# A change to a kernel

A Trainium2 kernel in raw Bass. Each change is traced through the code before it is run; then its result is given, and at the end why.

## The inputs

From the reference program:

~~~python
D_MODEL = 1024
BATCH = 1
SEQ = 512
DEPTH = 1
N_HEADS = 8
HEAD_DIM = 64
ATTN_WIDTH = N_HEADS * HEAD_DIM
IDX_HEADS = 4
IDX_DIM = 64
TOPK_MAX = 256
Q_BLOCK = 128
POOL_WINDOWS = (2, 4, 8, 16)
POOL_GROUPS = 4
POOL_GROUP_DIM = 128
POOL_WIDTH = POOL_GROUPS * POOL_GROUP_DIM
D_FF = 2816
CONV_WIDTH = 3
EPS = 1e-6
N_MOD = 6
IN_SIZES = (ATTN_WIDTH, ATTN_WIDTH, ATTN_WIDTH,
            IDX_HEADS * IDX_DIM, IDX_DIM, IDX_HEADS,
            POOL_WIDTH,
            D_MODEL, D_MODEL)
IN_TOTAL = sum(IN_SIZES)
kernel_name = "hybrid_dsa_pool_convffn_block"
_drawn_inputs = setup_inputs
def setup_inputs(seed: int = 0) -> dict:
    key = jax.random.key(seed)
    ks = jax.random.split(key, 20)
    f = jnp.float32
    D = D_MODEL
    nrm = lambda k, shape, fan: jax.random.normal(k, shape, f) * (fan ** -0.5)
    return {
        "x": jax.random.normal(ks[0], (BATCH, SEQ, D), f),
        "c": jax.random.normal(ks[1], (BATCH, D), f),
        "w_ada": nrm(ks[2], (DEPTH, D, N_MOD * D), D) * 0.5,
        "b_ada": jax.random.normal(ks[3], (DEPTH, N_MOD * D), f) * 0.02,
        "norm1_g": 1.0 + 0.05 * jax.random.normal(ks[4], (DEPTH, D), f),
        "w_in": nrm(ks[5], (DEPTH, D, IN_TOTAL), D),
        "q_norm_g": 1.0 + 0.05 * jax.random.normal(ks[6], (DEPTH, HEAD_DIM), f),
        "k_norm_g": 1.0 + 0.05 * jax.random.normal(ks[7], (DEPTH, HEAD_DIM), f),
        "w_attn_br": nrm(ks[8], (DEPTH, ATTN_WIDTH, D), ATTN_WIDTH),
        "w_pool_grp": nrm(ks[9], (DEPTH, POOL_GROUPS, POOL_GROUP_DIM, POOL_GROUP_DIM), POOL_GROUP_DIM),
        "pool_scale": 1.0 + 0.1 * jax.random.normal(ks[10], (DEPTH, POOL_WIDTH), f),
        "w_pool_br": nrm(ks[11], (DEPTH, POOL_WIDTH, D), POOL_WIDTH),
        "w_out": nrm(ks[12], (DEPTH, D, D), D),
        "norm2_g": 1.0 + 0.05 * jax.random.normal(ks[13], (DEPTH, D), f),
        "w_up": nrm(ks[14], (DEPTH, D, 2 * D_FF), D),
        "conv_w": nrm(ks[15], (DEPTH, CONV_WIDTH, 2 * D_FF), CONV_WIDTH),
        "conv_b": jax.random.normal(ks[16], (DEPTH, 2 * D_FF), f) * 0.02,
        "w_down": nrm(ks[17], (DEPTH, D_FF, D), D_FF),
    }
def setup_inputs(seed=0):
    import zlib
    import numpy as np
    out = dict(_drawn_inputs(seed))
    spreads = {}
    factors = {'norm1_g': 3.005,
     'q_norm_g': 8.0,
     'k_norm_g': 8.0,
     'pool_scale': 3.569,
     'norm2_g': 3.736,
     'conv_b': 8.0}
    for name, (base, spread) in spreads.items():
        noise = np.random.default_rng([zlib.crc32(name.encode()), seed]).standard_normal(out[name].shape)
        drawn = base * np.exp(spread * noise) if base else spread * noise
        out[name] = __import__('jax').numpy.asarray(drawn.astype(out[name].dtype))
    for name, factor in factors.items():
        out[name] = (out[name] * factor).astype(out[name].dtype)
    return out
~~~

## The kernel

This version passes the check below. Parts that the changes do not touch are left out, as marked.

~~~python
from contextlib import ExitStack
import concourse.bass as bass
from concourse import mybir
F32 = mybir.dt.float32
F32R = mybir.dt.float32r
ALU = mybir.AluOpType
ACT = mybir.ActivationFunctionType
AX_X = mybir.AxisListType.X
P = 128
S, D, FF = 512, 1024, 2816
H, HD = 8, 64
IH = 4
# ... lines 13 to 15 left out
NT = S // P
KD = D // P
# ... lines 18 to 20 left out
PAD = 16
WU = KD * P
# ... lines 23 to 41 left out
FILLERS = tuple((kind, m + n) for kind, m in (("gp", 2), ("pb", 0), ("gp", 4), ("pb", 2), ("gp", 6), ("pb", 4),
# ... lines 43 to 51 stand in the diff
THREE = ((0, 0), (0, 1), (1, 0))
HALVES = (slice(0, S // 2), slice(S // 2, S))
# ... lines 54 to 63 left out
SOURCES = {
# ... lines 65 to 68 left out
class Schedule:
# ... lines 70 to 74 left out
        self.item_of = []
        self.unit = {}
        self.chunk = {}
        self.bank = []
# ... lines 79 to 81 left out
        self.before = []
# ... lines 83 to 99 left out
    def first(self):
        for q in range(KQ):
            self.items.append(("first", "in", (C_Q, C_QI), 2 * q, 2 * q + 2, 1))
            self.last_use.append(None)
            for r in range(2):
                self.units.append((1, r, KS))
                self.house()
# ... lines 107 to 113 stand in the diff
        for part in range((k1 - k0) // 2):
            self.units.append((2, part, S))
            self.house(home and home(k0 // 2 + part))
# ... lines 117 to 119 left out
    def opens(self, name, drain, at=None):
        n = len(self.chunk)
        if at is None:
            banks = NBANK - 1 if name in FILLERS else NBANK
            at = self.ring = (self.ring + 1) % banks
        self.before.append(max((k for k in range(n) if self.bank[k] == at), default=None))
        self.bank.append(at)
        self.chunk[name] = n
        self.drains.append(drain)
    def product(self, kind, m):
# ... lines 130 to 136 left out
        w, c0, nk, drain, together = SOURCES[kind]
# ... lines 138 to 159 left out
        for k0 in range(0, KD, 4):
# ... lines 161 to 170 left out
        for k0 in range(0, KF, 4):
# ... lines 172 to 175 left out
def build_layer(nc, x, c, w_ada, b_ada, norm1_g, w_in, q_norm_g, k_norm_g, w_attn_br, w_pool_grp, pool_scale,
                w_pool_br, w_out, norm2_g, w_up, conv_w, conv_b, w_down, out):
    sch = schedule()
# ... lines 179 to 183 left out
    ada = w_ada[0].rearrange("(k p) n -> p k n", p=P)
# ... lines 185 to 192 left out
    with ExitStack() as ctx:
        at = [nc.sbuf_base + (-nc.sbuf_base) % 32]
# ... lines 195 to 206 left out
        ones = place("ones", [P, P], F32)
# ... lines 208 to 225 left out
        hT = place("hT", [P, 2, KD, S], F32R)
# ... lines 227 to 229 left out
        def arena(name, shape, dt, kb):
            return place(name, shape, dt, base + int(kb * K1))
# ... lines 232 to 254 left out
        work = arena("work", [P, NPAIRS - P], F32, 97.5)
# ... lines 256 to 262 stand in the diff
        ypool = arena("ypool", [P, KD, S], F32, 64)
# ... lines 264 to 266 left out
        macc = arena("macc", [P, D], F32, 103)
        eps = arena("eps", [P, 1], F32, 107)
        gate_row = arena("gate_row", [P, D], F32, 97)
        own = [arena(f"own{n}", [P, 2, WU], F32R, (0, 8, 64, 72)[n]) for n in range(NT)]
# ... lines 271 to 273 left out
        xs = arena("xs", [P, 2, D], F32, 48)
        full = arena("full", [P, 2, KD, P], F32, 56)
# ... lines 276 to 282 stand in the diff
        ya = arena("ya", [P, 2, S], F32, 88)
        yb = arena("yb", [P, 2, S], F32, 92)
        ost = arena("ost", [P, NT, S], F32, 88)
        banks = [ctx.enter_context(nc.psum_tensor(f"bank{n}", [P, S], F32)) for n in range(8)]
        SC, PT, OB = banks[3:5], banks[5:7], banks[7]
        HEADS = (OB, banks[2])
# ... lines 289 to 300 stand in the diff
        stage_in = [sem(f"stage_in{n}") for n in range(NSTAGE)]
# ... lines 302 to 307 left out
        used = sem("used")
# ... lines 309 to 322 left out
        sums_ok = sem("sums_ok")
        mod_sum = sem("mod_sum")
# ... lines 325 to 327 left out
        mod_col = sem("mod_col")
        mod_ok = sem("mod_ok")
# ... lines 330 to 351 left out
        v_ok = sem("v_ok")
# ... lines 353 to 355 left out
        p_ok = sem("p_ok")
# ... lines 357 to 370 left out
        m_hi = sem("m_hi")
        m_lo = sem("m_lo")
        gate_sum = sem("gate_sum")
        gate_ok = sem("gate_ok")
# ... lines 375 to 393 left out
        class Progress:
            def __init__(self, eng, step):
                self.eng, self.step, self.n, self.last = eng, step, {}, None
            def did(self, ins, signal=None):
                signal = self.step if signal is None else signal
# ... lines 399 to 402 left out
            def settle(self, mark=None):
                signal, n = mark or self.last
                self.eng.wait_ge(signal, n)
        def bank(name):
            return banks[sch.bank[sch.chunk[name]]]
# ... lines 408 to 414 left out
        def await_drained(eng, name):
            who, n = drained_count[sch.chunk[name]]
            eng.wait_ge(drained[who], n)
        def await_bank(eng, name):
            before = sch.before[sch.chunk[name]]
            if before is not None:
                who, n = drained_count[before]
                eng.wait_ge(drained[who], n)
# ... lines 423 to 429 left out
        def unit_source(n):
            nk, part, columns = sch.units[n]
# ... lines 432 to 443 left out
        def unit_split(n, part):
            nk, _, columns = sch.units[n]
# ... lines 446 to 452 left out
        def _(sp):
            def load_item(n):
# ... lines 455 to 458 left out
                kind, w, columns, k0, k1, chunks = item
                if kind == "first":
                    for c0, wide, c in FIRST_COLUMNS:
                        sp.dma_start(slot[:, 0:2 * KS].rearrange("p (k n) -> p k n", n=KS)[:, :, c:c + wide],
                                     weights[w][:, k0:k1, c0:c0 + wide]).then_inc(stage_in[n % NSTAGE], 16)
                    return
                if len(columns) == 2:
                    for part, c0 in enumerate(columns):
                        sp.dma_start(slot[:, part * WU:(part + 1) * WU].rearrange("p (k n) -> p k n", n=P),
                                     weights[w][:, k0:k1, c0:c0 + P]).then_inc(stage_in[n % NSTAGE], 16)
# ... lines 469 to 471 left out
                sp.dma_start(slot[:, 0:(k1 - k0) * wide].rearrange("p (k n) -> p k n", n=wide),
                             weights[w][:, k0:k1, c0:c0 + wide]).then_inc(stage_in[n % NSTAGE], 16)
# ... lines 474 to 480 left out
            def load_last(q):
                sp.dma_start(ada_last[q][:, :, :], ada[:, 2 * q:2 * q + 2, 5 * D:6 * D]
# ... lines 483 to 495 stand in the diff
                if n == KQ + 4:
                    sp.wait_ge(sums_ok, KQ - 1)
                    sp.dma_start(wgrp[:, :, :], w_pool_grp[0].rearrange("g c d -> c g d")).then_inc(wgrp_in, 16)
                if item[:3] == ("w", "up", (3 * P, FF + 3 * P)):
                    sp.wait_ge(x2_ok, 2 * NT)
                    sp.dma_start(gate_row[:, :], b_ada[0:1, 5 * D:6 * D].to_broadcast([P, D])).then_inc(gate_in, 16)
# ... lines 502 to 511 stand in the diff
                sp.dma_start(out[0, t * P:(t + 1) * P, half * S:(half + 1) * S], ost[:, t, :]).then_inc(stored[t], 16)
            for t in range(NT):
                sp.wait_ge(stored[t], 32)
        @block.gpsimd
        def _(pool):
# ... lines 517 to 519 left out
            pool.memset(ones[:, :], 1.0).then_inc(consts, 1)
# ... lines 521 to 539 left out
            def low_parts(upto):
                while summed[0] < upto:
                    n = summed[0]
                    pool.wait_ge(high, n + 1)
                    if unit_before(n) is not None:
                        pool.wait_ge(used, unit_before(n) + 1)
                    pool.tensor_tensor(unit_split(n, 1), unit_source(n), unit_split(n, 0).bitcast(F32),
                                       ALU.subtract).then_inc(low, 1)
                    summed[0] += 1
# ... lines 549 to 556 stand in the diff
                src, have = u[g % 2], 1
# ... lines 558 to 564 stand in the diff
                    if last:
# ... lines 566 to 569 left out
                    src, have = dst, 2 * have
# ... lines 571 to 603 left out
        def _(act):
            me = Progress(act, act_step)
            made = [0]
            def high_parts(upto):
                while made[0] < min(upto, len(sch.units)):
                    n = made[0]
                    if sch.item_of[n] is None:
                        act.wait_ge(wgrp_in, 16)
                    else:
                        await_item(act, sch.item_of[n])
                    if unit_before(n) is not None:
                        act.wait_ge(used, unit_before(n) + 1)
                        act.wait_ge(low, unit_before(n) + 1)
                    me.did(act.activation(unit_split(n, 0), unit_source(n), ACT.Copy), high)
                    made[0] += 1
# ... lines 619 to 646 left out
            for q in range(KQ):
                act.wait_ge(sums_ok, q + 1)
                me.did(act.activation(rowsum[:, :], OB[:, :], ACT.Copy), row_ok)
                high_parts(2 * q + 1)
                for k in (2 * q, 2 * q + 1):
                    act.wait_ge(n_ok, k + 1)
                    me.did(act.activation(hT[:, 0, k, :], full1[:, k % 2, :], ACT.Copy), h_hi)
                high_parts(2 * q + 2)
            high_parts(KD + 1)
# ... lines 656 to 662 stand in the diff
            me.did(act.activation(kiT[0:HD, 0, :], b[0:HD, :], ACT.Copy), part_hi)
# ... lines 664 to 679 left out
            def relus(upto):
                while relued[0] < upto:
                    index_relu(relued[0])
                    relued[0] += 1
# ... lines 684 to 688 left out
            def v_raw(m):
                chunk(("v", m))
                if m >= 2:
                    act.wait_ge(v_t, m - 1)
                me.did(act.activation(vraw[:, m % 2, :], bank(("v", m))[:, :], ACT.Copy), drained["act"])
            def mixed(g):
                name = ("mg", g)
                chunk(name)
                me.did(act.activation(mix[:, 0, g, :], bank(name)[:, :], ACT.Copy,
                                      scale=vec[:, V_POOL + g:V_POOL + g + 1]), part_hi)
            def k_spread(m):
                src = stat[:, 2, :].rearrange("p (t h) -> p t h", h=2 * H)[:, :, H + 2 * m:H + 2 * m + 2]
# ... lines 701 to 707 left out
            def u_raw(g):
                chunk(("u", g))
                if g >= 2:
                    act.wait_ge(p_ok, g - 1)
                me.did(act.activation(u[g % 2][:, PAD:PAD + S], bank(("u", g))[:, :], ACT.Copy), drained["act"])
            def pooled_high(g):
                act.wait_ge(p_ok, g + 1)
                if g >= 2:
                    act.wait_ge(used, sch.unit["mg", g - 2] + 1)
# ... lines 717 to 721 left out
            def pool_gate(m):
                chunk(("gp", m))
# ... lines 724 to 738 stand in the diff
# ... lines 739 to 814 left out
            def load_mid(n):
                if n == 0:
                    act.wait_ge(exp_ok, STEPS)
                if n == 1:
# ... lines 819 to 825 stand in the diff
                me.did(act.activation(merged[:, 0, m, :], msum[:, m % 2, :], ACT.Copy, scale=0.5), m_hi)
            load_mid(0)
            act.dma_start(gate_row[:, :], b_ada[0:1, 2 * D:3 * D].to_broadcast([P, D])).then_inc(gate_in, 16)
            load_mid(1)
            for m in range(0, KD, 2):
# ... lines 831 to 836 left out
# ... lines 837 to 843 stand in the diff
# ... lines 844 to 892 left out
            for m in range(KF):
# ... lines 894 to 899 left out
                await_drained(act, ("ua", m))
                me.did(act.activation(ya[:, m % 2, :], ya[:, m % 2, :], ACT.Silu), silu_ok)
            gu_high(KF - 1)
            for n in range(sch.unit["down", 0, 0], len(sch.units)):
                act.wait_ge(used, n + 1)
                high_parts(n + 1 + NRING)
        @block.vector
        def _(dve):
# ... lines 908 to 910 left out
            def vectors():
# ... lines 912 to 915 left out
                me.settle()
                me.did(dve.tensor_scalar(qgain[:, :], vec[:, V_Q:V_Q + 1], HD ** -0.5, None, ALU.mult), vecs)
                dve.wait_ge(consts, 13)
# ... lines 919 to 942 stand in the diff
                else:
                    dve.wait_ge(mod_sum, KD * ROW_TURN[j] + k)
                    me.did(dve.scalar_tensor_tensor(out=acc[:, :], in0=row, scalar=csil[:, k:k + 1],
                                                    in1=acc[:, :], op0=ALU.mult, op1=ALU.add), mod_sum)
            def mod_rows(j, q):
# ... lines 948 to 955 stand in the diff
                    me.settle()
                    me.did(dve.scalar_tensor_tensor(out=gs[:, 1, :], in0=mod[:, j * KD:(j + 1) * KD], scalar=1.0,
                                                    in1=vec[:, V_NORM2:V_NORM2 + KD], op0=ALU.add, op1=ALU.mult),
                           gain_ok)
# ... lines 960 to 967 left out
            def low_parts(upto):
                while lowered[0] < upto:
                    n = lowered[0]
                    dve.wait_ge(high, n + 1)
                    if unit_before(n) is not None:
                        dve.wait_ge(used, unit_before(n) + 1)
# ... lines 974 to 1004 left out
            for q in range(KQ):
# ... lines 1006 to 1013 left out
# ... lines 1014 to 1019 stand in the diff
# ... lines 1020 to 1025 left out
            def query_low(n):
                dve.wait_ge(part_hi, 4 + n + 1)
                me.did(dve.scalar_tensor_tensor(out=qT[:, 1, n, :], in0=bank(("q", n))[:, :], scalar=qgain[:, 0:1],
# ... lines 1029 to 1035 stand in the diff
                return tensor[:, offset(i) - P:offset(i + 1) - P]
            def index_sum(n):
                i, h = n // IH + 1, n % IH
                acc = row_of(iscore, i)
                dve.wait_ge(i_relu, n + 1)
                me.settle()
                w = wi[:, i * IH + h:i * IH + h + 1]
                r = relu[:, n % 2, 0:(i + 1) * P]
                if h == 0:
                    me.did(dve.tensor_scalar(acc, r, w, None, ALU.mult), i_sum)
                else:
                    me.did(dve.scalar_tensor_tensor(out=acc, in0=r, scalar=w, in1=acc, op0=ALU.mult, op1=ALU.add),
                           i_sum)
                if h == IH - 1:
                    me.settle()
                    me.did(dve.tensor_tensor(acc[:, i * P:], acc[:, i * P:], cap[:, :], ALU.min))
            rounds = [0]
            def top_rounds(n):
                for _ in range(n):
                    src = work if rounds[0] else iscore
                    me.settle()
                    found = [me.did(dve.max(top8[:, i, :], row_of(src, i))) for i in range(1, NT)]
                    for i in range(1, NT):
                        me.settle(found[i - 1])
# ... lines 1060 to 1071 stand in the diff
                                                scalar=vec[:, V_POOL + g:V_POOL + g + 1],
                                                in1=mix[:, 0, g, :].bitcast(F32),
# ... lines 1074 to 1080 stand in the diff
                me.did(dve.scalar_tensor_tensor(out=mean[:, window - 1:], in0=src[:, PAD + window - 1:],
                                                scalar=1.0 / window, in1=own[:, PAD + window - 1:],
                                                op0=ALU.mult, op1=ALU.subtract))
                me.did(dve.tensor_tensor(mean[:, 0:window - 1], src[:, PAD:PAD + window - 1], invn[:, 0:window - 1],
                                         ALU.mult))
                me.settle()
                me.did(dve.tensor_tensor(mean[:, 0:window - 1], mean[:, 0:window - 1], own[:, PAD:PAD + window - 1],
                                         ALU.subtract), p_ok)
            def k_normed(m):
# ... lines 1090 to 1106 stand in the diff
                me.did(dve.tensor_scalar(dsel[:, offset(i):offset(i + 1)], row_of(work, i), TAKEN_BELOW, BIG,
# ... lines 1108 to 1126 left out
            for t in range(SLOTS):
# ... lines 1128 to 1149 left out
                if t and filler(t - 1)[1] == "low" and filler(t - 1)[0][0] == "pb":
# ... lines 1151 to 1153 left out
                    dve.wait_ge(drained["act"], drained_count[sch.chunk["gp", m]][1])
# ... lines 1155 to 1166 stand in the diff
                                                in1=merged[:, 0, m, :].bitcast(F32), op0=ALU.mult, op1=ALU.subtract),
                       m_lo)
# ... lines 1169 to 1176 stand in the diff
                await_chunk(dve, ("ab", m))
                dve.wait_ge(drained["act"], drained_count[sch.chunk["ga", m]][1])
                if m >= 2:
                    dve.wait_ge(m_lo, m - 1)
                me.did(dve.scalar_tensor_tensor(out=msum[:, m % 2, :], in0=tga[:, m % 4, :], scalar=1.0,
                                                in1=bank(("ab", m))[:, :], op0=ALU.add, op1=ALU.mult), drained["dve"])
# ... lines 1183 to 1188 stand in the diff
                cols = slice(half * S, (half + 1) * S)
# ... lines 1190 to 1194 left out
            def wo_residual(half, t):
                cols = slice(half * S, (half + 1) * S)
                if t == NT - 1:
                    done, waits = used, sch.unit["out", half, NT - 1] + 1
# ... lines 1199 to 1223 left out
            token_sum(0)
# ... lines 1225 to 1230 stand in the diff
                token_inverse(t)
# ... lines 1232 to 1265 left out
            for half in range(2):
                for t in range(NT):
                    if t == NT - 1:
                        done, waits = used, sch.unit["down", half, KF // 2 - 1] + 1
# ... lines 1270 to 1275 left out
        def _(pe):
            def high_products(n, out_bank, rhs, tokens=slice(0, S), blocks=None):
                hi = unit_split(n, 0)
                pe.wait_ge(high, n + 1)
                for k in blocks or range(sch.units[n][0]):
# ... lines 1281 to 1291 stand in the diff
                        mm.then_inc(signal, 1)
            def tile_products(n, out_bank, rows_of, t, k0, first, last):
# ... lines 1294 to 1301 left out
            def product(name, rhs):
                await_bank(pe, name)
# ... lines 1304 to 1340 left out
            def first_products(k, made, part, a, names=FIRST, start=False, stop=False):
                pe.wait_ge(made, k + 1)
                pe.wait_ge((high, low)[a], k + 1)
                for name in names:
                    at = FIRST_AT[FIRST.index(name)]
# ... lines 1346 to 1352 left out
            for k in range(KD - 1):
# ... lines 1354 to 1357 left out
                first_products(k, h_hi, 0, 1).then_inc(used, 1)
                if k % 2 == 0 and k < KD - 2:
                    first_sums(k // 2 + 1)
            for name in FIRST:
                first_products(KD - 1, h_hi, 0, 0, (name,))
                first_products(KD - 1, h_lo, 1, 0, (name,))
                first_products(KD - 1, h_hi, 0, 1, (name,), stop=True).then_inc(used if name == FIRST[-1] else first_ok, 1)
# ... lines 1365 to 1377 stand in the diff
            def wi_turn():
                pe.wait_ge(wi_row, 1)
                for t in range(NT):
                    mm = pe.transpose(OB[:, WC + t * IH:WC + (t + 1) * IH], wiT[0:IH, t * P:(t + 1) * P],
                                      ident[0:IH, 0:IH])
                mm.then_inc(wi_t, 1)
# ... lines 1384 to 1390 stand in the diff
                    for e in range(2):
                        r = slice(e * HD, (e + 1) * HD)
                        mm = pe.matmul(SC[e][:, 0:(i + 1) * P], qiT[r, a, h // 2, i * P:(i + 1) * P],
                                       kiT[r, b, 0:(i + 1) * P], start=(a, b) == (0, 0), stop=a == 1)
                        if a == 1:
                            mm.then_inc(i_dot, 1)
            def squares(n):
                pe.wait_ge(sq_ok, n + 1)
                if n == 0:
                    pe.wait_ge(wi_ok, 1)
                for t in range(NT):
                    mm = pe.matmul(OB[:, t * 2 * H + 2 * n:t * 2 * H + 2 * n + 2], sq[:, n % 2, t * P:(t + 1) * P],
                                   halves[:, :], start=True, stop=True)
                mm.then_inc(sq_used, 1)
            def v_turn(m):
# ... lines 1406 to 1411 stand in the diff
            def k_turn(m):
# ... lines 1413 to 1418 stand in the diff
            def group(g):
# ... lines 1420 to 1447 stand in the diff
            v_turn(2)
            product(("u", 0), hT)
# ... lines 1450 to 1455 stand in the diff
                product(("k", m), hT)
                squares(KA + m - 1)
            await_bank(pe, ("gp", 0))
# ... lines 1459 to 1464 left out
            await_bank(pe, ("gp", 1))
# ... lines 1466 to 1469 left out
            for t in range(SLOTS - 1):
# ... lines 1471 to 1496 left out
                if filler(t) and t < STEPS + 3:
                    name, part = filler(t)
                    if part == "high":
# ... lines 1500 to 1507 stand in the diff
                    pe.wait_ge(pt_ok, t - 3)
                    if t - 5 == 2 * NT:
                        who, n = drained_count[max(k for k in range(sch.chunk[FILLERS[0]]) if sch.bank[k] == 2)]
# ... lines 1511 to 1518 stand in the diff
                                           vS[:, j, h + e, :], pT[:, (t - 5 + e) % 3, j * P:(j + 1) * P],
# ... lines 1520 to 1522 left out
            low_products(sch.unit[FILLERS[-1]], bank(FILLERS[-1]), hT)
            pe.wait_ge(head_lo, KA)
# ... lines 1525 to 1532 stand in the diff
            def await_tile_bank(name):
                await_bank(pe, name)
                if name == ("wo", 1, 2):
                    pe.wait_ge(gate_ok, 2)
                if name[0] == "dn" and sch.bank[sch.chunk[name]] in (5, 6):
                    pe.wait_ge(gate_ok, 4)
            def x2_turn(t):
                if t == 0:
                    for n in (1, 2):
                        await_drained(pe, ("wo", 0, n))
# ... lines 1543 to 1548 stand in the diff
                    pe.wait_ge(xs_ok, 2 * t + half + 1)
# ... lines 1550 to 1553 left out
            for pair in range(NT):
                pe.wait_ge(m_lo, 2 * pair + 2)
                for t in range(NT):
# ... lines 1557 to 1561 left out
                    if t == NT - 1:
                        mm.then_inc(used, 1)
                    elif pair == NT - 1:
                        mm.then_inc(wo_done, 1)
                if pair == NT - 2:
                    await_bank(pe, ("wo", 1, 2))
                    gate_sums(2, 0)
            for t in range(NT):
                name = ("wo", 1, t)
                await_tile_bank(name)
                for pair in range(NT):
                    mm = tile_products(sch.unit["out", 1, pair], bank(name), merged, t, 2 * pair, pair == 0,
                                       pair == NT - 1)
                    if t == NT - 1:
                        mm.then_inc(used, 1)
                    elif pair == NT - 1:
# ... lines 1578 to 1583 stand in the diff
            for half in range(2):
                pe.wait_ge(h2_lo, NT * (half + 1))
                for n, name in enumerate(firsts):
                    if half == 0:
                        await_bank(pe, name)
# ... lines 1589 to 1613 left out
def kernel(**inputs):
# ... lines 1615 to 1620 left out
    for name in _INS:
        a = _np.ascontiguousarray(inputs[name])
        arrays[f"in_{name}_dram"] = a
        args.append(nc.dram_tensor(f"in_{name}_dram", a.shape, _mybir.dt.from_np(a.dtype), kind="ExternalInput").ap())
    for i, (shape, dtype) in enumerate(_OUTS):
        dt = _mybir.dt.from_np(_np.dtype(dtype))
        args.append(nc.dram_tensor(f"out_{i}_dram", shape, dt, kind="ExternalOutput").ap())
# ... lines 1628 to 1631 left out
~~~

## The check

Each version is built for the chip and then run in the instruction-level simulator with its race detector on. The run must end, and the outputs must be finite and agree with the reference within bounds. A version can fail by a data race, a semaphore race, a deadlock, NaN or inf, wrong values, a read of memory that it has not written, or a refusal by the build. The simulator fills memory that was never written with NaN and refuses most reads of bytes that still belong to an earlier tile.

## Change 1, to the kernel above

~~~diff
--- before.py
+++ after.py
@@ -43,9 +43,11 @@
                                               ("pb", 6), ("ga", 0), ("ga", 2)) for n in range(2))
 MC, WC = 480, NT * 2 * H
 ROW_LOADS = 11
-ROW_TURN = {3: 0, 4: 1, 2: 2, 5: 3}
+ROW_TURN = {3: 0, 2: 1, 4: 2, 5: 3}
+COLUMN_TURN = {3: 0, 4: 1}
 FIRST = (("qi", 0), ("qi", 1), ("kw", 0), ("q", 0), ("q", 1), ("q", 2), ("q", 3))
 FIRST_AT = (512, 640, 768, 0, 128, 256, 384)
+FIRST_BANK = (3, 4, 0, 1, 2, 5, 6)
 FIRST_COLUMNS = ((C_Q, 512, 0), (C_QI, 384, 512))
 KS = 896
 KQ = KD // 2
@@ -107,7 +109,7 @@
                 self.item_of.append(q)
                 self.last_use[q] = ("unit", len(self.units))
         for at, name in enumerate(FIRST):
-            self.opens(name, "dve", at)
+            self.opens(name, "dve", FIRST_BANK[at])
         self.ring = NBANK - 1
     def block_rows(self, w, k0, k1, half, home=None):
         item = self.stage(w, (half * S,), k0, k1, NT)
@@ -256,7 +258,8 @@
         relu = arena("relu", [P, 2, S], F32, 102)
         kroot = arena("kroot", [P, KA, S], F32, 16)
         u = [arena(f"u{n}", [P, PAD + S], F32, 64 + 2.0625 * n) for n in range(2)]
-        wsum = [arena(f"wsum{n}", [P, PAD + S], F32, 68.125 + 2.0625 * n) for n in range(2)]
+        wsum = [[arena(f"wsum{g}_{n}", [P, PAD + S], F32, (68.125, 16)[g] + 2.0625 * n) for n in range(2)]
+                for g in range(2)]
         pmean = [arena(f"pmean{n}", [P, S], F32, 72.25 + 2 * n) for n in range(2)]
         pooled = [arena(f"pooled{n}", [P, 2, S], F32R, (103, 80)[n]) for n in range(2)]
         mix = arena("mix", [P, 2, KA, S], F32R, 48)
@@ -276,7 +279,9 @@
         merged = arena("merged", [P, 2, KD, S], F32R, 16)
         tga = arena("tga", [P, 4, S], F32, 48)
         msum = arena("msum", [P, 2, S], F32, 84)
-        ada_row = [arena(f"ada_row{n}", [P, D], F32, (40, 44)[n]) for n in range(2)]
+        ada_row = [arena(f"ada_row{n}", [P, D], F32, 16 + 4 * n) for n in range(KD)]
+        macc_rows = arena("macc_rows", [P, D], F32, 50)
+        macc_gain = arena("macc_gain", [P, D], F32, 84)
         ada_mid = [arena(f"ada_mid{n}", [P, 2, D], F32, (88, 56)[n]) for n in range(2)]
         ada_last = [arena(f"ada_last{q}", [P, 2, D], F32, (20, 28, 36, 72)[q]) for q in range(KD // 2)]
         guT = arena("guT", [P, 2, KF, S], F32R, 0)
@@ -289,12 +294,16 @@
         TURN = ((SC[1], PT[0]), (PT[1], OB))
         def gate_banks(n):
             return PT if n else (OB, banks[sch.bank[sch.chunk["wo", 1, 2]]])
+        def accumulator(j):
+            return {3: macc_rows, 4: macc_gain}.get(j, macc)
+        def column_bank(j):
+            return {3: PT[0], 4: OB}[j]
         def sem(name):
             return ctx.enter_context(nc.semaphore(name))
         rows_in = sem("rows_in")
         x_in = [sem(f"x_in{t}") for t in range(NT)]
         wgrp_in = sem("wgrp_in")
-        ada_row_in = [sem(f"ada_row_in{n}") for n in range(2)]
+        ada_row_in = [sem(f"ada_row_in{n}") for n in range(KD)]
         ada_mid_in = [sem(f"ada_mid_in{n}") for n in range(2)]
         ada_last_in = [sem(f"ada_last_in{q}") for q in range(KD // 2)]
         ada_in = [[sem(f"ada_in{q}_{half}") for half in range(2)] for q in range(KQ)]
@@ -483,13 +492,10 @@
                              ).then_inc(ada_last_in[q], 16)
             for t in range(NT):
                 sp.dma_start(xtok[:, t, :], x[0, t * P:(t + 1) * P, :]).then_inc(x_in[t], 16)
-            def load_row(r):
-                if r >= 2:
-                    sp.wait_ge(mod_sum, KD * ROW_TURN[3] + r - 1)
-                j, k = 3 + r // KD, r % KD
-                sp.dma_start(ada_row[r % 2][:, :], ada[:, k, j * D:(j + 1) * D]).then_inc(ada_row_in[r % 2], 16)
-            rows_after = sorted({sch.item_of[sch.unit[name]] for name in FILLERS})
-            rows_after.append(rows_after[-1] + 1)
+            def load_row(k):
+                if k % 4 == 0:
+                    sp.wait_ge(sums_ok, k // 4 + 1)
+                sp.dma_start(ada_row[k][:, :], ada[:, k, 3 * D:4 * D]).then_inc(ada_row_in[k], 16)
             for n, item in enumerate(sch.items):
                 if n < KQ:
                     load_first(n)
@@ -502,10 +508,9 @@
                     for q in range(KD // 2):
                         load_last(q)
                 load_item(n)
-                if n in rows_after:
-                    i = rows_after.index(n)
-                    load_row(2 * i)
-                    load_row(2 * i + 1)
+                if n == KQ - 1:
+                    for k in range(KD):
+                        load_row(k)
             for n in range(2 * NT):
                 half, t = divmod(n, NT)
                 sp.wait_ge(out_ok, n + 1)
@@ -549,8 +554,10 @@
             adds = [0]
             def window_sums(g):
                 pool.wait_ge(drained["act"], drained_count[sch.chunk["u", g]][1])
-                if g:
-                    pool.wait_ge(p_ok, g)
+                if g == 1:
+                    pool.wait_ge(mod_sum, KD)
+                if g >= 2:
+                    pool.wait_ge(p_ok, g - 1)
                 if g < 2:
                     pool.memset(u[g][:, 0:PAD], 0.0).then_inc(pad_ok, 1)
                     pool.wait_ge(pad_ok, g + 1)
@@ -558,7 +565,7 @@
                 while have < WINDOWS[g]:
                     if have > 1:
                         pool.wait_ge(w_step, adds[0])
-                    dst = wsum[0] if src is not wsum[0] else wsum[1]
+                    dst = wsum[g % 2][0] if src is not wsum[g % 2][0] else wsum[g % 2][1]
                     last = 2 * have == WINDOWS[g]
                     ins = pool.tensor_tensor(dst[:, 2 * have - 1:], src[:, 2 * have - 1:],
                                              src[:, have - 1:PAD + S - have], ALU.add)
@@ -656,7 +663,6 @@
             for m in range(2):
                 await_chunk(act, ("qi", m))
                 me.did(act.activation(qiT[:, 0, m, :], bank(("qi", m))[:, :], ACT.Copy), part_hi)
-            high_parts(KD + 2)
             await_chunk(act, ("kw", 0))
             b = bank(("kw", 0))
             me.did(act.activation(wiT[0:IH, :], b[HD:HD + IH, :], ACT.Copy), wi_row)
@@ -724,15 +730,19 @@
                 me.did(act.activation(ypool[:, m, :], bank(("gp", m))[:, :], ACT.Tanh, scale=0.5), drained["act"])
             query(0)
             query(1)
+            relus(2)
+            high_parts(KD + 2)
+            relus(6)
+            high_parts(KD + 3)
+            relus(8)
             query(2)
-            high_parts(KD + 3)
-            relus(2)
+            relus(10)
+            act.wait_ge(mod_sum, KD)
+            v_raw(0)
+            relus(12)
             query(3)
-            v_raw(0)
-            relus(8)
             v_raw(1)
             v_kept(0)
-            relus(12)
             v_raw(2)
             v_kept(1)
             v_raw(3)
@@ -819,7 +829,8 @@
                     act.wait_ge(used, sch.unit["pb", KD - 1] + 1)
                 if n >= 2:
                     act.wait_ge(mod_sum, KD * ROW_TURN[2] + 2 * (n - 1))
-                act.dma_start(ada_mid[n % 2][:, :, :], ada[:, 2 * n:2 * n + 2, 2 * D:3 * D]
+                j, q = (2, 4)[n // 4], n % 4
+                act.dma_start(ada_mid[n % 2][:, :, :], ada[:, 2 * q:2 * q + 2, j * D:(j + 1) * D]
                               ).then_inc(ada_mid_in[n % 2], 16)
             def merged_high(m):
                 act.wait_ge(m_ok, m + 1)
@@ -837,7 +848,11 @@
                 if m + 4 < KD:
                     gate(m + 4)
                     gate(m + 5)
+            load_mid(4)
+            load_mid(5)
             high_parts(sch.unit["out", 1, NT - 1] + 1)
+            load_mid(6)
+            load_mid(7)
             def square_half(half, t):
                 act.wait_ge(x2_ok, half * NT + t + 1)
                 if half or t:
@@ -919,24 +934,24 @@
                 me.did(dve.reciprocal(invn[:, :], invn[:, :]))
             def mod_row_of(j, k):
                 q, r = divmod(k, 2)
-                if j in (3, 4):
-                    n = KD * (j - 3) + k
-                    dve.wait_ge(ada_row_in[n % 2], 16 * (n // 2 + 1))
-                    row = ada_row[n % 2][:, :]
-                elif j == 2:
+                if j == 3:
+                    dve.wait_ge(ada_row_in[k], 16)
+                    row = ada_row[k][:, :]
+                elif j in (2, 4):
+                    n = q + (0, 4)[j // 4]
                     if r == 0:
-                        dve.wait_ge(ada_mid_in[q % 2], 16 * (q // 2 + 1))
-                    row = ada_mid[q % 2][:, r, :]
+                        dve.wait_ge(ada_mid_in[n % 2], 16 * (n // 2 + 1))
+                    row = ada_mid[n % 2][:, r, :]
                 else:
                     if r == 0:
                         dve.wait_ge(ada_last_in[q], 16)
                     row = ada_last[q][:, r, :]
-                acc = macc
+                acc = accumulator(j)
                 if k == 0:
-                    if j == 3:
+                    if j == 2:
                         dve.wait_ge(used, sch.unit["mg", KA - 2] + 1)
-                    if j in (4, 2):
-                        dve.wait_ge(mod_col, ROW_TURN[j])
+                    if j == 4:
+                        dve.wait_ge(m_lo, KD)
                     if j == 5:
                         dve.wait_ge(gate_sum, 2)
                     me.did(dve.tensor_scalar(acc[:, :], row, csil[:, 0:1], None, ALU.mult), mod_sum)
@@ -948,8 +963,8 @@
                 mod_row_of(j, 2 * q)
                 mod_row_of(j, 2 * q + 1)
             def mod_vector(j):
-                dve.wait_ge(mod_col, ROW_TURN[j] + 1)
-                src = OB[:, MC:MC + KD]
+                dve.wait_ge(mod_col, COLUMN_TURN[j] + 1)
+                src = column_bank(j)[:, MC:MC + KD]
                 me.did(dve.tensor_tensor(mod[:, j * KD:(j + 1) * KD], src,
                                          vec[:, V_ADA + j * KD:V_ADA + (j + 1) * KD], ALU.add), mod_ok)
                 if j == 4:
@@ -1014,6 +1029,8 @@
                 for k in (2 * q, 2 * q + 1):
                     first_low(k)
                     low_parts(k + 1)
+                for k in ((), (0, 1, 2), (3, 4, 5, 6), (7,))[q]:
+                    mod_row_of(3, k)
             def low_of(out_ap, full, hi, signal):
                 me.did(dve.tensor_tensor(out_ap, full, hi.bitcast(F32), ALU.subtract), signal)
             for m in range(2):
@@ -1029,7 +1046,6 @@
                                                 in1=qT[:, 0, n, :].bitcast(F32), op0=ALU.mult, op1=ALU.subtract),
                        drained["dve"])
             query_low(0)
-            query_low(1)
             dve.wait_ge(wi_t, 1)
             me.did(dve.tensor_scalar(wi[:, :], OB[:, WC:WC + NT * IH], IH ** -0.5, None, ALU.mult), wi_ok)
             def row_of(tensor, i):
@@ -1060,12 +1076,15 @@
                         me.did(dve.match_replace(out=row_of(work, i), in_to_replace=top8[:, i, :],
                                                  in_values=row_of(src, i), imm_value=TAKEN))
                     rounds[0] += 1
-            query_low(2)
             index_sum(0)
             index_sum(1)
+            query_low(1)
+            for n in range(2, 10):
+                index_sum(n)
+            query_low(2)
+            for n in range(10, IH * (NT - 1)):
+                index_sum(n)
             query_low(3)
-            for n in range(2, IH * (NT - 1)):
-                index_sum(n)
             def mixed(g):
                 dve.wait_ge(part_hi, 4 + KA + g + 1)
                 me.did(dve.scalar_tensor_tensor(out=mix[:, 1, g, :], in0=bank(("mg", g))[:, :],
@@ -1074,7 +1093,7 @@
                                                 op0=ALU.mult, op1=ALU.subtract), drained["dve"])
             def pool_mean(g):
                 window = WINDOWS[g]
-                src, own, mean = wsum[g % 2], u[g % 2], pmean[g % 2]
+                src, own, mean = wsum[g % 2][g % 2], u[g % 2], pmean[g % 2]
                 dve.wait_ge(w_ok, g + 1)
                 if g >= 2:
                     dve.wait_ge(p_lo, g - 1)
@@ -1090,17 +1109,18 @@
                 dve.wait_ge(kroot_t, m + 1)
                 me.did(dve.scalar_tensor_tensor(out=kraw[:, m, :], in0=kraw[:, m, :], scalar=vec[:, V_K:V_K + 1],
                                                 in1=(SC + PT)[m][:, :], op0=ALU.mult, op1=ALU.mult), kn_ok)
-            top_rounds(3)
+            top_rounds(8)
             pool_mean(0)
             top_rounds(2)
             pool_mean(1)
+            mod_vector(3)
+            top_rounds(2)
+            pool_mean(2)
             top_rounds(1)
-            pool_mean(2)
+            mixed(0)
+            pool_mean(3)
             top_rounds(2)
-            pool_mean(3)
-            for m in range(2):
-                top_rounds(1)
-                mixed(m)
+            mixed(1)
             top_rounds(TOPK // 8 - rounds[0])
             me.settle()
             for i in range(1, NT):
@@ -1155,12 +1175,6 @@
                     me.did(dve.scalar_tensor_tensor(out=ypool[:, m, :], in0=ypool[:, m, :], scalar=1.0,
                                                     in1=bank(name)[:, :], op0=ALU.add, op1=ALU.mult),
                            drained["dve"])
-                if t % 2 and t < 2 * KD:
-                    mod_row_of(3, t // 2)
-                if t == 19:
-                    mod_vector(3)
-                if t % 2 and 20 <= t < 20 + 2 * KD:
-                    mod_row_of(4, (t - 20) // 2)
             def merged_low(m):
                 dve.wait_ge(m_hi, m + 1)
                 me.did(dve.scalar_tensor_tensor(out=merged[:, 1, m, :], in0=msum[:, m % 2, :], scalar=0.5,
@@ -1169,8 +1183,6 @@
             for m in range(KD):
                 if m:
                     merged_low(m - 1)
-                if m == 2:
-                    mod_vector(4)
                 if m in (2, 4):
                     mod_rows(2, m - 2)
                     mod_rows(2, m - 1)
@@ -1183,6 +1195,8 @@
                 me.settle()
                 me.did(dve.tensor_tensor(msum[:, m % 2, :], msum[:, m % 2, :], ypool[:, m, :], ALU.add), m_ok)
             merged_low(KD - 1)
+            for q in range(KD // 2):
+                mod_rows(4, q)
             gate_vector(0)
             me.settle()
             def residual(n, half, t, done, waits, into, signal):
@@ -1225,6 +1239,9 @@
             token_inverse(0)
             for t in (1, 2):
                 wo_residual(1, t)
+                if t == 1:
+                    mod_vector(4)
+                    me.settle()
                 h2_full(t - 1, 0)
                 token_sum(t)
                 h2_full(t - 1, 1)
@@ -1281,11 +1298,11 @@
                     for part in range(2):
                         pe.matmul(out_bank[:, tokens], hi[:, k, :], rhs[:, part, k, tokens],
                                   start=k == 0 and part == 0, stop=False)
-            def low_products(n, out_bank, rhs, tokens=slice(0, S), signal=used):
+            def low_products(n, out_bank, rhs, tokens=slice(0, S), signal=used, blocks=None):
                 nk = sch.units[n][0]
                 lo = unit_split(n, 1)
                 pe.wait_ge(low, n + 1)
-                for k in range(nk):
+                for k in blocks or range(nk):
                     mm = pe.matmul(out_bank[:, tokens], lo[:, k, :], rhs[:, 0, k, tokens], start=False,
                                    stop=k == nk - 1)
                     if k == nk - 1 and signal is not None:
@@ -1365,13 +1382,12 @@
             def mod_columns(j):
                 pe.wait_ge(mod_sum, KD * (ROW_TURN[j] + 1))
                 for k in range(KD):
-                    mm = pe.matmul(OB[:, MC + k:MC + k + 1], macc[:, k * P:(k + 1) * P], ones[:, 0:1],
+                    mm = pe.matmul(column_bank(j)[:, MC + k:MC + k + 1], accumulator(j)[:, k * P:(k + 1) * P],
+                                   ones[:, 0:1],
                                    start=True, stop=True)
                 mm.then_inc(mod_col, 1)
             def gate_sums(j, n):
                 pe.wait_ge(mod_sum, KD * (ROW_TURN[j] + 1))
-                if n == 0:
-                    pe.wait_ge(mod_ok, ROW_TURN[4] + 1)
                 for half in range(2):
                     pe.matmul(gate_banks(n)[half][:, :], ones[:, :], macc[:, half * S:(half + 1) * S],
                               start=True, stop=True).then_inc(gate_sum, 1)
@@ -1384,7 +1400,7 @@
             def index_dots(n):
                 i, h = n // IH + 1, n % IH
                 if n == 0:
-                    await_drained(pe, ("q", 1))
+                    await_drained(pe, ("kw", 0))
                 else:
                     pe.wait_ge(i_relu, n)
                 for a, b in THREE:
@@ -1406,6 +1422,8 @@
                 pe.wait_ge(drained["act"], drained_count[sch.chunk["v", m]][1])
                 if m >= 2:
                     pe.wait_ge(v_ok, m - 1)
+                else:
+                    await_drained(pe, ("q", 2 + m))
                 for t in range(NT):
                     mm = pe.transpose(PT[m % 2][:, t * P:(t + 1) * P], vraw[:, m % 2, t * P:(t + 1) * P], ident[:, :])
                 mm.then_inc(v_t, 1)
@@ -1413,6 +1431,7 @@
                 pe.wait_ge(kroot_ok, m + 1)
                 if m >= 2:
                     pe.wait_ge(v_ok, m + 1)
+                    pe.wait_ge(mod_ok, 1)
                 for t in range(NT):
                     mm = pe.transpose((SC + PT)[m][:, t * P:(t + 1) * P], kroot[:, m, t * P:(t + 1) * P], ident[:, :])
                 mm.then_inc(kroot_t, 1)
@@ -1420,28 +1439,34 @@
                 pe.wait_ge(p_lo, g + 1)
                 product(("mg", g), pooled[g % 2][:, :, :].rearrange("p a (k n) -> p a k n", k=1))
             wi_turn()
-            halves_of = (range(0, KD // 2), range(KD // 2, KD))
+            def value_high(m, k0, k1):
+                high_products(sch.unit["v", m], bank(("v", m)), hT, blocks=range(k0, k1))
+            def value_low(m, k0, k1):
+                low_products(sch.unit["v", m], bank(("v", m)), hT, blocks=range(k0, k1))
+            index_dots(0)
             await_bank(pe, ("v", 0))
-            high_products(sch.unit["v", 0], bank(("v", 0)), hT)
+            value_high(0, 0, 3)
+            index_dots(2)
+            value_high(0, 3, 6)
+            index_dots(4)
+            value_high(0, 6, 8)
+            value_low(0, 0, 2)
+            index_dots(6)
             squares(0)
+            value_low(0, 2, 5)
+            index_dots(8)
+            value_low(0, 5, 8)
+            await_bank(pe, ("v", 1))
+            value_high(1, 0, 1)
             squares(1)
-            index_dots(0)
-            low_products(sch.unit["v", 0], bank(("v", 0)), hT)
-            index_dots(2)
+            index_dots(10)
+            value_high(1, 1, 8)
             squares(2)
-            squares(3)
-            await_bank(pe, ("v", 1))
-            high_products(sch.unit["v", 1], bank(("v", 1)), hT, blocks=halves_of[0])
-            index_dots(4)
-            high_products(sch.unit["v", 1], bank(("v", 1)), hT, blocks=halves_of[1])
-            index_dots(6)
             low_products(sch.unit["v", 1], bank(("v", 1)), hT)
             v_turn(0)
-            index_dots(8)
             await_bank(pe, ("v", 2))
-            high_products(sch.unit["v", 2], bank(("v", 2)), hT, blocks=halves_of[0])
-            index_dots(10)
-            high_products(sch.unit["v", 2], bank(("v", 2)), hT, blocks=halves_of[1])
+            high_products(sch.unit["v", 2], bank(("v", 2)), hT)
+            squares(3)
             low_products(sch.unit["v", 2], bank(("v", 2)), hT)
             v_turn(1)
             product(("v", 3), hT)
@@ -1450,6 +1475,9 @@
             v_turn(3)
             for g in range(1, KA):
                 product(("u", g), hT)
+                if g == 1:
+                    pe.wait_ge(v_ok, NT - 1)
+                    mod_columns(3)
             product(("k", 0), hT)
             for m in range(1, KA):
                 group(m - 1)
@@ -1500,8 +1528,6 @@
                         await_bank(pe, name)
                     (high_products if part == "high" else low_products)(
                         sch.unit[name], bank(name), mix if name[0] == "pb" else hT)
-                if t == 18:
-                    mod_columns(3)
                 if t % 2 and 5 <= t < STEPS + 4:
                     h, i = step_of(t - 5)
                     m = h // 2
@@ -1511,8 +1537,6 @@
                         pe.wait_ge(drained[who], n)
                     if (t - 5) % (2 * NT) == 0 and m >= 2:
                         pe.wait_ge(head_lo, m - 1)
-                    if t - 5 == 4 * NT:
-                        pe.wait_ge(mod_ok, ROW_TURN[3] + 1)
                     for j in range(i + 1):
                         for e in range(2):
                             mm = pe.matmul(HEADS[m % 2][e * HD:(e + 1) * HD, i * P:(i + 1) * P],
@@ -1525,8 +1549,6 @@
             for m in range(0, KD, 2):
                 for n in (m, m + 1):
                     product(("ab", n), qT)
-                if m == 0:
-                    mod_columns(4)
                 if m + 4 < KD:
                     for n in (m + 4, m + 5):
                         product(("ga", n), hT)
@@ -1543,6 +1565,7 @@
                 if t == 1:
                     await_drained(pe, ("wo", 0, NT - 1))
                     pe.wait_ge(gate_ok, 2)
+                    pe.wait_ge(mod_ok, 2)
                 if t >= 2:
                     pe.wait_ge(full_ok, 2 * (t - 1))
                 for half in range(2):
@@ -1578,6 +1601,9 @@
                         mm.then_inc(wo_done, 1)
                     if t == NT - 1 and pair == 0:
                         x2_turn(1)
+                if t == 0:
+                    pe.wait_ge(gate_ok, 2)
+                    mod_columns(4)
                 if t == 1:
                     x2_turn(0)
             firsts = (("ua", 0), ("ub", 0), ("ua", 1), ("ub", 1))
~~~

### Trace

1. The hunks in order.
- `ROW_TURN` becomes 3, 2, 4, 5; `COLUMN_TURN` and `FIRST_BANK` are new. Chunks of FIRST land in banks 3, 4, 0, 1, 2, 5, 6.
- `wsum` becomes two pairs, the second at 16 KiB. `ada_row` becomes eight 4 KiB rows at 16 to 48. `macc_rows` is at 50, `macc_gain` at 84.
- `accumulator` and `column_bank` are added, and `ada_row_in` has eight semaphores.
- SP loads the eight rows after item KQ-1. Pool waits change for g of 1 and above.
- ACT reorders high parts, relus, queries and v_raw, and issues mid loads 4 to 7.
- DVE moves the row sums, `mod_vector`, `query_low`, the top rounds and `mixed`.
- PE gains block-wise low products, reordered index dots and squares, and moved `mod_columns` with changed waits.

2. FIRST banks. qi0 is in 3, qi1 in 4, kw0 in 0, q0 to q3 in 1, 2, 5, 6. `self.ring = NBANK - 1` is unchanged. `SC = banks[3:5]`, so `index_dots(0)` overwrites qi0 and qi1. It awaits drained kw0, third in the DVE drain order after both qi chunks. The high copies on ACT precede those drains through `part_hi`. For the value chunks, `before` is computed from `self.bank`, so it follows the remap. Closed.

3. PT holds q2 and q3. `v_turn(0)` writes bank 5 and `v_turn(1)` bank 6; the new `await_drained(pe, ("q", 2 + m))` covers both. Could it cycle? q2 is drained after `index_sum(9)`, which needs relus to 10. PE has issued `index_dots(8)` by then. q3 needs `index_sum(11)`, ACT `relus(12)`, `v_raw(0)` and `query(3)`. `index_dots(10)` and all of v0 stand before `v_turn(0)` on PE. No cycle.

4. Index loop with squares. dots(0) feeds relus 0 and 1; dots(2) waits `i_relu` 2. `high_parts(KD + 2)`, unit 9, now sits after relus(2). Unit 10 is made before relus(8), and dots(8) waits on relu 8. If unit 10 shared a ring place with unit 8, ACT would wait for v0's end, which follows dots(8). NRING is in left-out lines. A shorter distance than two cannot be inferred; the old code prepared units 8, 9 and 10 ahead, which fits three places without proving it. This remains an unseen dependency. `query(2)` comes after relus(8), and PE runs squares(0) right after dots(6). `query(3)` has squares(1) before dots(10). Thus reuse of `sq[:, n % 2]` finds earlier squares issued.

5. Block-wise low products. `value_low(0, 0, 2)`, (2, 5) and (5, 8) cover k 0 to 7 once. The `used` increment occurs only at `k == nk - 1`. `start` is true only for k 0, part 0 in value_high. Interleaved dots use other banks, so by the Trainium skill's PSUM page, where a first matmul clears bits only in its own bank and quadrants, v0's sum survives.

6. Row loads. SP waits `sums_ok` 1 before rows 0 to 3 and 2 before rows 4 to 7. DVE consumes rows 0 to 2 after q=1, 3 to 6 after q=2, 7 after q=3. Row 4's wait is met by the sums for q=1, ahead of DVE's q=2 use. Each row has its own semaphore at 16, so no two DMAs in flight share one. The early tenants of 16 to 48 and 50 to 54 are left out; the printed waits order the loads after the first sums, and a conflict with unseen tenants cannot be established.

7. End of the row buffers. ACT waits `mod_sum` KD before v_raw(0). Pool waits the same before g=1 writes at 16 KiB. Does `mod_sum` mix turns? The DVE order is j=3 (to 8), j=2 (to 16), j=4 (to 24), j=5, matching `ROW_TURN`.

8. Window sums. g=0 does one step and ends in wsum[0][0]; g=1 two steps, [1][1]; g=2 three, [0][0]; g=3 four, [1][1]. `pool_mean` reads `wsum[g % 2][g % 2]`, which matches. Pool g=2 waits p_ok 1 and g=3 waits p_ok 2, so each pair's previous reader is done. `kroot` shares 16 to 20 KiB; its use needs k-square statistics, after PE's later groups, but ACT's exact order against g=3 is left out.

9. `mod_columns(3)` writes PT[0] after v_ok 3, so the v_turn(2) copy has left bank 5. `k_turn(2)` reuses the bank only after `mod_ok` 1. DVE calls `mod_vector(3)` after pool_mean(1); PE reaches the columns after u1, whose raw copy needs no p_ok. `macc_rows` overlaps mix[:, 0, 1:3]; ACT writes mix 1 only after mg1, which PE issues after the columns, and matmuls complete in order. Sound.

10. `mixed(0)` now precedes `pool_mean(3)`. Group 0 needs only p_lo 1. A cycle would need ACT to put pooled_high(3) before mixed(0); that order is left out, so no failure follows.

11. j=2 starts after used of mg2, the last user of pooled[0], which covers macc's bytes. Mid loads: n=4 waits 8+6=14, n=5 16, n=6 18, n=7 20; each is the count after the same slot's previous pair. DVE waits 16·(n//2+1), so 48 for n=4 and 64 for n=6. The values agree.

12. ACT issues load 6 after all `out` high parts. DVE needs it before `gate_vector(0)`, and PE needs gate_ok for wo 1,2. Do the high parts need PE past that? The second half's four units are all read for t=0 and released only at t=3, so they must coexist already. They can depend only on units before the second half. The first-half pairs need m_lo up to 8, given before `mod_rows(4, q)`. gate_sums(2, 0) needs 16, already present. No deadlock.

13. `macc_gain` covers msum. j=4 starts after m_lo KD, and each m_lo follows m_hi, so both readers are done. `mod_columns(4)` writes OB after gate_ok 2, when the gate's read is over. DVE consumes it after wo_residual(1,1), which needs only wo t=1. x2_turn(1) reuses OB after mod_ok 2. The old mod_ok wait in gate_sums guarded a j=4 read that no longer precedes it. `me.settle()` stands before h2_full(0,0), the first reader of the new gain.

14. Operands: the columns are SBUF fp32 matmuls into PSUM, read by DVE; Pool touches only SBUF. The legal classes are unchanged.

15. No printed line yields a fault. The riskiest access is the reuse of bank 5 and OB for the modulation columns, closed by `pe.wait_ge(mod_ok, 1)` and `pe.wait_ge(mod_ok, 2)`. Residual risk is a deadlock from ACT's unseen order or a race with an unseen arena tenant. The forecast is a pass.

Verdict before the run: it passes the check (chance of passing: 73 in 100).

### Result

The version passed the check. It also gave the right result on a Trainium2 chip.

## Why change 1 passed

A near version failed with a data race:

~~~text
RaceCondition: Single-core race (core 0)
WRITE(macc_gain_140) without proper synchronization with prior op READ(msum_130) which is DVE instruction #423, but this WRITE is only synchronized with DVE instructions through #422.
Prior Instruction I-2924 : DVE TensorScalarPtr wait:S[m_hi]>=8 out=[dt.float32r@merged_128_set+7680:[[8192, 128], [1, 512]]] in=[dt.float32@msum_130_set+512:[[1024, 128], [1, 512]], 0.5, dt.float32@merged_128_set+3584:[[8192, 128], [1, 512]]] op0=AluOpType.mult reverse0=False op1=AluOpType.subtract reverse1=False apply_transpose=False is_tensor_scalar_addr=False is_scalar_tensor_tensor=True is_tensor_tensor_scan=False negate_second_output=False  update:S[m_lo]++1
[cut]
~~~

From that version to this one:

~~~diff
--- before.py
+++ after.py
@@ -951,4 +951,6 @@
                     if j == 2:
                         dve.wait_ge(used, sch.unit["mg", KA - 2] + 1)
+                    if j == 4:
+                        dve.wait_ge(m_lo, KD)
                     if j == 5:
                         dve.wait_ge(gate_sum, 2)
~~~

The riskiest reuse is `macc_gain`. `arena("macc_gain", [P, D], F32, 84)` and `msum = arena("msum", [P, 2, S], F32, 84)` both fill 84 to 88 KiB. The last reader of `msum` is `merged_low(KD - 1)`, on m=7. Directly after it `mod_rows(4, 0)` begins, and its k=0 `tensor_scalar` overwrites those bytes.

`dve.wait_ge(m_lo, KD)` keeps this right: the eighth `m_lo` increment comes from that last reader. ACT's copies are finished too, because each `merged_low(m)` waits `m_hi` m+1.

The near version lacks only that wait. Its message names the pair: the write of `macc_gain` against DVE instruction #423, which reads `msum_130_set+512` (the odd half, m=7), waits `m_hi` 8 and increments `m_lo`. The write was ordered only through #422. The `ada_mid_in` wait covers the incoming row, not this read.

The deciding rule is the message's: program order on DVE does not order a write behind an earlier read of the same bytes. The Trainium skill's VectorE page measures same-engine read-after-write, not this write-after-read. The passing version ran correctly on the chip; no chip run of the near version is shown.

The trace in hindsight. Step 13 decided it: it found the overlap and the wait on `m_lo` KD, though it spoke of m_lo following m_hi rather than of the same-engine hazard.

Step 8, "shares 16 to 20 KiB", is false: two sums of 2.0625 KiB reach 20.125, all inside `kroot`.

Step 10, "Group 0 needs only p_lo 1", is false: `product` also calls `await_bank`, and `group(0)` stands behind `product(("k", 0), hT)`.

Steps 4, 6, 8, 10 and 12 rested partly on left-out lines: ring depth, earlier tenants, ACT order. Step 13's "needs only wo t=1" did too. The passes settle that no deadlock or detected race arose from these in this version.

To carry over. When a new buffer is laid over an old one and its first write shares DVE with the old buffer's last reader, check for a wait that covers that reader's completion (here its own count) or an explicit drain; here a wait on the incoming DMA does not supply it.
